# A change to a kernel

A Trainium2 kernel in Tile. Each change is traced through the code before it is run; then its result is given, and at the end why.

## The inputs

From the reference program:

~~~python
D_MODEL = 2048
BATCH = 1
SEQ = 256
DEPTH = 1
N_BRANCH = 4
BRANCH_WIDTH = D_MODEL // 4
LRU_WIDTH = BRANCH_WIDTH
LRU_BLOCKS = 8
LRU_BLOCK_DIM = LRU_WIDTH // LRU_BLOCKS
LRU_CONV = 4
LRU_C = 8.0
POOL_WIDTH = BRANCH_WIDTH
POOL_WINDOWS = (2, 4, 8, 16)
POOL_GROUPS = 4
POOL_GROUP_DIM = POOL_WIDTH // POOL_GROUPS
SCONV_WIDTH = BRANCH_WIDTH
SCONV_K = 3
ATTN_HEADS = 8
HEAD_DIM = BRANCH_WIDTH // ATTN_HEADS
ATTN_WIDTH = ATTN_HEADS * HEAD_DIM
Q_BLOCK = 128
D_FF = 4 * D_MODEL
EPS = 1e-6
IN_SIZES = (LRU_WIDTH, POOL_WIDTH, 3 * SCONV_WIDTH, 3 * ATTN_WIDTH, ATTN_HEADS, N_BRANCH * D_MODEL)
N_IN = sum(IN_SIZES)
HEAD_DIM_2 = 128
DIL_GROUPS = ((128, 1), (512, 4), (2048, 16))
HEADS_PER_DIL_GROUP = 4
N_HEADS_A = HEADS_PER_DIL_GROUP * len(DIL_GROUPS)
N_HEADS_B = 4
WIDTH_A = N_HEADS_A * HEAD_DIM_2
WIDTH_B = N_HEADS_B * HEAD_DIM_2
A_OUT = HEADS_PER_DIL_GROUP * HEAD_DIM_2
D_IN = 3 * WIDTH_A + 3 * WIDTH_B + 2 * D_MODEL
D_FF_2 = 5632
CONV_WIDTH = 3
def setup_inputs(seed=0):
    out = dict(first_inputs(seed))
    for name, value in second_inputs(seed + 1).items():
        if name != "x":
            out[name + "_2"] = value
    return out
def setup_inputs(seed=0):
    import zlib
    import numpy as np
    out = dict(_drawn_inputs(seed))
    spreads = {}
    factors = {'lru_br': 40.266, 'lru_bi': 28.859, 'q_norm_g': 4.137, 'k_norm_g': 4.253, 'conv_b_2': 8.0}
    for name, (base, spread) in spreads.items():
        noise = np.random.default_rng([zlib.crc32(name.encode()), seed]).standard_normal(out[name].shape)
        drawn = base * np.exp(spread * noise) if base else spread * noise
        out[name] = __import__('jax').numpy.asarray(drawn.astype(out[name].dtype))
    for name, factor in factors.items():
        out[name] = (out[name] * factor).astype(out[name].dtype)
    return out
~~~

## The kernel

This version passes the check below. Parts that the changes do not touch are left out, as marked.

~~~python
import math
from contextlib import ExitStack
import numpy as np
import concourse.bass as bass
import concourse.tile as tile
from concourse import mybir
from concourse._compat import with_exitstack
F32 = mybir.dt.float32
F32R = mybir.dt.float32r
AF = mybir.ActivationFunctionType
ALU = mybir.AluOpType
P = 128
SEQ = 256
# ... lines 14 to 18 left out
FF2 = 5632
C1 = [8] * 8
C2 = [8, 8, 8, 8, 6, 6]
# ... lines 22 to 29 stand in the diff
    a = w.reshape(k // (gk * P), gk, P, n // (nb * P), nb * P)
    return np.ascontiguousarray(a.transpose(3, 0, 2, 1, 4)).reshape(-1, P, gk * nb * P)
def _chunk_units(w, chunks):
# ... lines 33 to 39 left out
VEC = {}
def _vec_layout():
    o = 0
    for name, n in (
        ("norm_mix_g", 16), ("norm_mlp_g", 16), ("lru_w", 16), ("lru_b", 4), ("lru_br", 4),
        ("lru_bi", 4), ("lru_lam", 4), ("pool_scale", 4), ("sconv_w", 12), ("q_g", 1), ("k_g", 1),
        ("forget_b", 1), ("g_mix_pre_2", 16), ("g_mix_post_2", 16), ("g_ffn_pre_2", 16),
        ("g_ffn_post_2", 16), ("conv_w_2", 264), ("conv_b_2", 88),
# ... lines 48 to 51 left out
NVEC = _vec_layout()
def _pack(inp):
# ... lines 54 to 79 left out
    wr, wi = i["lru_wr"][0], i["lru_wi"][0]
# ... lines 81 to 91 left out
    def head(m, h):
# ... lines 93 to 112 left out
    vec = np.zeros((P, NVEC), np.float32)
# ... lines 114 to 137 left out
def _consts():
# ... lines 139 to 166 left out
    for g, (win, dil) in enumerate(((128, 1), (512, 4), (2048, 16))):
# ... lines 168 to 175 left out
    m[:, 256:384] = (r[None, :] > r[:, None])
    m[:, 384:512] = -(r[:, None] > r[None, :]).astype(np.float32)
    m[:, 512:640] = -1.0
# ... lines 179 to 192 stand in the diff
        pool = lambda name, **kw: ctx.enter_context(tc.tile_pool(name=name, **kw))
        self.cp = pool("cp", bufs=1)
        self.wp = pool("wp", bufs=1)
# ... lines 196 to 202 stand in the diff
        return self.gp.tile(list(shape), dt, name=f"g{self.n}", tag="g", bufs=NGRAN)
    def tmp(self, shape=(P, 2, SEQ), dt=F32, tag="t", bufs=3):
        self.n += 1
        return self.tp.tile(list(shape), dt, name=f"t{self.n}", tag=tag, bufs=bufs)
    def small(self, n=2):
        self.n += 1
        return self.tp.tile([P, n], F32, name=f"s{self.n}", tag="s", bufs=24)
    def ps(self):
        self.n += 1
        return self.pp.tile([P, 512], F32, name=f"m{self.n}", tag="m", bufs=4)
    def load(self, src):
        t = self.gran(src.shape)
        self.nc.sync.dma_start(t, src)
        return t
# ... lines 217 to 304 stand in the diff
            x = g.hl[kt]
            first, last = kt == 0, kt == g.nkt - 1
            if g.kind == "as":
                for t in range(2):
                    xh, xl = x[:, t * P:(t + 1) * P], x[:, SEQ + t * P:SEQ + (t + 1) * P]
                    o = g.ps[:, t, :]
                    nc.tensor.matmul(o, xh, hi[:, j * w:(j + 1) * w], start=first, stop=False)
                    nc.tensor.matmul(o, xh, lo[:, j * w:(j + 1) * w], start=False, stop=False)
                    nc.tensor.matmul(o, xl, hi[:, j * w:(j + 1) * w], start=False, stop=last)
                continue
            for b in range(g.nb):
                o = g.ps[:, b, :]
                h = hi[:, j * w + b * P:j * w + (b + 1) * P]
                l = lo[:, j * w + b * P:j * w + (b + 1) * P]
                if g.kind == "fold":
                    o = o[:, 0:SEQ]
                    nc.tensor.matmul(o, h, x[:, 0:SEQ], start=first, stop=False)
                    nc.tensor.matmul(o, h, x[:, SEQ:], start=False, stop=False)
                    nc.tensor.matmul(o, l, x[:, 0:SEQ], start=False, stop=last)
# ... lines 324 to 342 stand in the diff
            nc.scalar.copy(hl[:, 0:SEQ], src)
            nc.vector.tensor_tensor(hl[:, SEQ:], src, hl[:, 0:SEQ], op=ALU.subtract)
# ... lines 345 to 371 stand in the diff
        acc = st["acc"]
        ps = self.ps()
        for t in range(2):
            for h in range(2):
                nc.tensor.matmul(ps[:, 2 * t:2 * t + 2], acc[:, h, t * P:(t + 1) * P], self.ones[:, 0:2],
# ... lines 377 to 382 left out
        st["tok"] = y
        yield
        b = self.gran((P, 2, P))
# ... lines 386 to 390 left out
        row = self.gran()
        nc.scalar.copy(row[:, 0], ps2[:, 0:SEQ])
        nc.scalar.copy(row[:, 1], ps2[:, 0:SEQ])
        st["row"] = row
# ... lines 395 to 401 left out
    def prologue(self, dma):
        nc, a = self.nc, self.a
        self.vecs = self.cp.tile([P, NVEC], F32, name="vecs")
        nc.sync.dma_start(self.vecs, a["vec"])
        x = [self.gran() for _ in range(8)]
        ax = a["x"].rearrange("p (t n s) -> p t n s", n=2, s=SEQ)
        def loadx(q):
            for t in range(2 * q, 2 * q + 2):
                nc.sync.dma_start(x[t], ax[:, t])
        loadx(0)
        dma()
        base = self.cp.tile([P, a["c_base"].shape[1]], F32, name="base")
        nc.sync.dma_start(base, a["c_base"])
        loadx(1)
        loadx(2)
        dma()
        loadx(3)
        self.ident = base[:, 0:P]
        self.ones = base[:, P:2 * P]
        self.inv = base[:, 2 * P:2 * P + 16]
        self.selw = base[:, 2 * P + 16:2 * P + 160]
        self.hmask = base[:, 2 * P + 160:2 * P + 168]
        self.st1 = {}
        def prep():
            for t in range(8):
                for j in range(2):
# ... lines 428 to 444 stand in the diff
        self.xn1 = xn = []
        st = None
        self.x = [None] * 8
        qk, f, v, xs = [], [], [], []
        self.y = [[None] * 4 for _ in range(4)]
        done = {"n": 0}
        def side(gen):
            def wrapped():
                yield from gen
                done["n"] += 1
            self.side.append(wrapped())
# ... lines 456 to 464 stand in the diff
                        side(fn())
            return evac
        def evac_f(ps):
# ... lines 468 to 481 stand in the diff
            return [[(ap[g * per + j], nk) for j in range(per)] for g in range(ap.shape[0] // per)]
        lru = lambda: self.lru(xs)
# ... lines 484 to 495 stand in the diff
        self.merged = merged = []
        macc = {}
# ... lines 498 to 510 stand in the diff
                else:
                    nc.vector.tensor_tensor(g, ps[:, :, 0:SEQ], g, op=ALU.mult)
                    nc.vector.tensor_tensor(macc[j], macc[j], g, op=ALU.add)
                if k == 0 and j >= 6:
                    ax = a["x"].rearrange("p (t n s) -> p t n s", n=2, s=SEQ)
# ... lines 516 to 526 stand in the diff
        AHEAD = 2
        for j in range(8 + AHEAD):
            for k in range(4):
                if j < 8:
                    G.append(Group("ws", 2, gu[4 * j + k], xn, evac_gate(j, k)))
                jb = j - AHEAD
                if jb >= 0:
                    need = (lambda: done["n"] == NSIDE) if jb == 0 else None
                    G.append(Group("fold", 2, bu[4 * jb + k], self.y[k], evac_branch(jb, k), need))
        del G[-1:-1]
        self.st2 = {}
# ... lines 538 to 549 stand in the diff
        for t, u in enumerate(us(a["w_out"], 2, 8)):
            G.append(Group("ws", 2, u, merged, evac_out(t)))
        hid = [[] for _ in C1]
        self.st3 = {}
# ... lines 554 to 579 stand in the diff
        up = us(a["w_up"], 2, 8)
        downs, o = [], 0
        for c, n in enumerate(C1):
            row = []
            for t in range(8):
                e = P * n * 256
                row.append([(a["w_down"][o:o + e].rearrange("(p e) -> p e", p=P), n)])
                o += e
            downs.append(row)
        ui = 0
        for c in range(len(C1) + 1):
            if c < len(C1):
                for _ in range(C1[c] // 2):
                    G.append(Group("ws", 2, up[ui], u1, evac_up(c)))
                    ui += 1
            if c > 0:
                for t in range(8):
                    G.append(Group("ws", 2, downs[c - 1][t], hid[c - 1], evac_down(c - 1, t)))
        return G
    def lru(self, xs):
        nc = self.nc
        w2 = self.wlru
        lam, _ = VEC["lru_lam"][0], 0
# ... lines 603 to 606 left out
        nc.scalar.activation(e, e, AF.Exp, scale=-1.0)
        nc.scalar.activation(e, e, AF.Ln, bias=1.0)
# ... lines 609 to 613 left out
        us = []
        for i in range(2):
            x = xs[i]
            u = self.gran()
            for j in range(2):
                t = 2 * i + j
                nc.vector.tensor_scalar(u[:, j], x[:, j], self.vec("lru_w", 12 + t), self.vec("lru_b", t),
                                        op0=ALU.mult, op1=ALU.add)
                for k in range(1, 4):
                    nc.vector.scalar_tensor_tensor(u[:, j, k:], x[:, j, :SEQ - k], self.vec("lru_w", (3 - k) * 4 + t),
                                                   u[:, j, k:], op0=ALU.mult, op1=ALU.add)
                yield
            us.append(u)
        rs, gs = [], []
        for i in range(2):
            pr, pi = self.ps(), self.ps()
            for j in range(2):
                t = 2 * i + j
                nc.tensor.matmul(pr[:, j * SEQ:(j + 1) * SEQ], w2[0][:, t * P:(t + 1) * P], us[i][:, j], start=True, stop=True)
                nc.tensor.matmul(pi[:, j * SEQ:(j + 1) * SEQ], w2[1][:, t * P:(t + 1) * P], us[i][:, j], start=True, stop=True)
            yield
            r, g = self.gran(), self.gran()
            for j in range(2):
                t = 2 * i + j
                nc.scalar.activation(r[:, j], pr[:, j * SEQ:(j + 1) * SEQ], AF.Sigmoid, bias=self.vec("lru_br", t))
                nc.scalar.activation(g[:, j], pi[:, j * SEQ:(j + 1) * SEQ], AF.Sigmoid, bias=self.vec("lru_bi", t))
            nc.vector.tensor_tensor(us[i], us[i], g, op=ALU.mult)
# ... lines 641 to 643 left out
        for i in range(2):
            for j in range(2):
                t = 2 * i + j
                nc.scalar.activation(gs[i][:, j], rs[i][:, j], AF.Tanh, scale=c8[:, t:t + 1])
                nc.scalar.activation(rs[i][:, j], rs[i][:, j], AF.Exp, scale=c8[:, t:t + 1])
            yield
# ... lines 650 to 656 stand in the diff
                yield
        for i in range(2):
            nc.scalar.activation(gs[i], gs[i], AF.Sqrt)
        yield
# ... lines 661 to 667 stand in the diff
        xs[0] = xs[1] = None
    def emit_y(self, k, t, src, scale=None):
        hl = self.hl_tile()
        self.split_act(hl, src, scale)
        self.y[k][t] = hl
    def pool(self, xs, half):
        nc = self.nc
        x = xs[2 + half]
        for j in range(2):
            g = 2 * half + j
            src = x[:, j]
            s = None
            for d in range(g + 1):
                k = 1 << d
                n = self.gran((P, SEQ))
                nc.vector.tensor_tensor(n[:, k:], src[:, k:], src[:, :SEQ - k], op=ALU.add)
                nc.vector.tensor_copy(n[:, 0:k], src[:, 0:k])
                src = n
# ... lines 686 to 692 stand in the diff
            nc.vector.tensor_tensor(pl[:, 0:win - 1], e[:, 0:win - 1], x[:, j, 0:win - 1], op=ALU.subtract)
            yield
            ps = self.ps()
            nc.tensor.matmul(ps[:, 0:SEQ], self.wpool[:, g * P:(g + 1) * P], pl, start=True, stop=True)
            yield
            self.emit_y(1, g, ps[:, 0:SEQ], self.vec("pool_scale", g))
            yield
        xs[2 + half] = None
    def sconv(self, xs, half):
        nc = self.nc
        a, b, c = xs[4 + 3 * half], xs[5 + 3 * half], xs[6 + 3 * half]
        flat = [a[:, 0], a[:, 1], b[:, 0], b[:, 1], c[:, 0], c[:, 1]]
# ... lines 705 to 711 stand in the diff
            yield
            for k in (1, 2):
                nc.vector.scalar_tensor_tensor(o[:, k:], v[:, :SEQ - k], self.vec("sconv_w", (2 - k) * 4 + t),
# ... lines 715 to 721 left out
    def attn1(self, qk, f, v):
# ... lines 723 to 727 left out
        nc.vector.tensor_scalar(z, z, self.vec("forget_b"), None, op0=ALU.add)
        nc.scalar.activation(sc, z, AF.Abs)
        nc.scalar.activation(sc, sc, AF.Exp, scale=-1.0)
# ... lines 731 to 737 stand in the diff
        yield
        L, X = lx[:, 0], lx[:, 1]
        nc.vector.tensor_copy(L[0:8], sc[0:8])
# ... lines 741 to 744 left out
        ps = self.ps()
        for t in range(4):
            sq = self.tmp()
            nc.scalar.activation(sq, qk[t], AF.Square)
# ... lines 749 to 753 left out
        vv, r = self.gran(), self.gran()
# ... lines 755 to 760 left out
        nc.vector.tensor_scalar(q8, self.vec("q_g"), 0.125, None, op0=ALU.mult)
        yield
        for t in range(4):
# ... lines 764 to 769 left out
            g = q8 if t < 2 else self.vec("k_g")
            nc.vector.scalar_tensor_tensor(qk[t].rearrange("p n s -> p (n s)"), qk[t].rearrange("p n s -> p (n s)"), g,
                                           ps, op0=ALU.mult, op1=ALU.mult)
            yield
        for t in range(4):
            q, k = qk[t // 2][:, t % 2], qk[2 + t // 2][:, t % 2]
# ... lines 776 to 803 left out
            for hh in range(2):
                pt = yield from self.transp(es[hh])
# ... lines 806 to 812 left out
    def softmax(self, S, mask, scale):
# ... lines 814 to 816 left out
        for i, (lo, hi) in enumerate(((0, P), (P, 384))):
            nc.vector.tensor_tensor_reduce(out=e[:, lo:hi], in0=S[:, lo:hi], in1=mask[:, lo:hi], scale=scale,
# ... lines 819 to 822 left out
        for i, (lo, hi) in enumerate(((0, P), (P, 384))):
            nc.scalar.activation(e[:, lo:hi], e[:, lo:hi], AF.Exp, bias=ng[:, i:i + 1], accum_out=sm[:, i:i + 1])
        return e, sm
    def rowscale(self, e, r):
        for i, (lo, hi) in enumerate(((0, P), (P, 384))):
            self.nc.vector.tensor_scalar(e[:, lo:hi], e[:, lo:hi], r[:, i:i + 1], None, op0=ALU.mult)
    def transp(self, e):
        nc = self.nc
        ps = self.ps()
# ... lines 832 to 834 left out
        pt = self.gran((P, 384))
        nc.vector.tensor_copy(pt, ps[:, 0:384])
        yield
        return pt
    def pv(self, y, v, pt, first, last):
        nc = self.nc
        nc.tensor.matmul(y[:, 0:SEQ], v[:, 0], pt[:, 0:SEQ], start=first, stop=False)
        nc.tensor.matmul(y[:, P:SEQ], v[:, 1], pt[:, SEQ:384], start=False, stop=last)
    def block2(self):
        nc, a = self.nc, self.a
        G = []
        xn, st = self.xn2, self.st3
# ... lines 847 to 849 left out
        def side(gen):
            def wrapped():
                yield from gen
                done["n"] += 1
            self.side.append(wrapped())
        def us(ap, per, nk):
# ... lines 856 to 862 stand in the diff
                o = self.gran((P, 512))
                nc.scalar.activation(o, ps[:, t], AF.Copy, scale=st["tok"][:, t:t + 1])
                v.append(o)
# ... lines 866 to 874 stand in the diff
                    cur.clear()
                    return
                s = (i - 4) // 3
                if len(cur) == 1:
                    bms[s] = [self.load(a["c_bm"][4 * g + s]) for g in range(3)]
                if len(cur) == 3:
                    side(self.dil(s, list(cur), v, bms.pop(s)))
                    cur.clear()
            return evac
        vu = us(a["w2_v"], 4, 4)
        qu = us(a["w2_qk"], 2, 8)
        G.append(Group("as", 4, vu[0], xn, evac_v))
        for i in range(4):
            G.append(Group("ws", 2, qu[i], xn, evac_qk(i)))
        for i in range(1, 4):
            G.append(Group("as", 4, vu[i], xn, evac_v))
        for i in range(4, 16):
            G.append(Group("ws", 2, qu[i], xn, evac_qk(i)))
        gate, macc = {}, {}
        merged = []
# ... lines 895 to 907 stand in the diff
                else:
# ... lines 909 to 918 stand in the diff
        for j in range(8 + AHEAD):
            for k in range(2):
                if j < 8:
                    G.append(Group("ws", 2, gu[2 * j + k], xn, evac_gate(j, k)))
                jb = j - AHEAD
                if jb >= 0:
# ... lines 925 to 930 stand in the diff
        def post(src, sta, gname, then):
            yield from self.rstd(sta)
            for t in range(8):
                row = sta["row"]
                nc.vector.tensor_tensor(src[t], src[t], row, op=ALU.mult)
# ... lines 936 to 978 stand in the diff
        hid = [[] for _ in C2]
# ... lines 980 to 1013 stand in the diff
        def evac_down(c, t):
# ... lines 1015 to 1025 stand in the diff
        up = us(a["w2_up"], 2, 8)
        downs, o = [], 0
        for c, n in enumerate(C2):
            row = []
            for t in range(8):
                el = P * n * 256
                row.append([(a["w2_down"][o:o + el].rearrange("(p e) -> p e", p=P), n)])
                o += el
            downs.append(row)
        ui = 0
        for c in range(len(C2) + 1):
            if c < len(C2):
                for _ in range(C2[c]):
                    G.append(Group("ws", 2, up[ui], u2, evac_up(c, ui)))
                    ui += 1
            if c > 0:
# ... lines 1042 to 1053 stand in the diff
            return evac
        for t, u in enumerate(us(a["w2_pg"], 2, 8)):
            G.append(Group("ws", 2, u, ph, evac_pg(t)))
        return G
    def stick(self, h, qk, v):
        nc = self.nc
        q, k = qk[:, 0], qk[:, 1]
# ... lines 1061 to 1067 left out
        e, z = self.gran((P, 384)), self.gran((P, 384))
        nc.scalar.activation(e, S[:, 0:384], AF.Abs, scale=SCALE2)
        nc.scalar.activation(e, e, AF.Exp, scale=-1.0)
        nc.scalar.activation(e, e, AF.Ln, bias=1.0)
        nc.vector.tensor_scalar(z, S[:, 0:384], SCALE2, None, op0=ALU.mult)
        yield
        sp = self.gran((P, 384))
        nc.vector.scalar_tensor_tensor(e, z, 0.0, e, op0=ALU.max, op1=ALU.add)
        nc.vector.tensor_tensor(sp, e, mask, op=ALU.mult)
        nc.vector.tensor_tensor(z, z, e, op=ALU.subtract)
        yield
        ps = self.ps()
# ... lines 1080 to 1092 left out
        hl = self.hl_tile()
        self.split_act(hl, y[:, 0:SEQ])
        self.y2[1][h] = hl
    def dil(self, s, qks, v, bms):
# ... lines 1097 to 1131 left out
        for g in range(3):
            pt = yield from self.transp(es[g])
# ... lines 1134 to 1138 left out
        hl = self.hl_tile()
# ... lines 1140 to 1142 left out
def body(ctx: ExitStack, tc: tile.TileContext, a, out):
    b = Builder(tc, ctx, a, out)
    ctx.enter_context(tc.manual_schedule())
    groups = b.block1()
# ... lines 1147 to 1160 left out
~~~

## The check

Each version is built for the chip and then run in the instruction-level simulator with its race detector on. The run must end, and the outputs must be finite and agree with the reference within bounds. A version can fail by a data race, a semaphore race, a deadlock, NaN or inf, wrong values, a read of memory that it has not written, or a refusal by the build. The simulator fills memory that was never written with NaN and refuses most reads of bytes that still belong to an earlier tile. Tile gives a tile its slot at its first write; tiles of one tag take their slots in the order in which the code first writes them, while other ready work may be reordered; a deadlock over slots is found when the kernel is built.

## Change 1, to the kernel above

~~~diff
--- before.py
+++ after.py
@@ -22,8 +22,9 @@
 HD2 = 128
 SCALE2 = 1.0 / math.sqrt(HD2)
 NRAW = 3
-NSPLIT = 7
-NGRAN = 55
+NHI = 7
+NLO = 6
+NGRAN = 54
 WIDTH = 2
 def _units(w, gk, nb):
     k, n = w.shape
@@ -179,14 +180,17 @@
     c["c_stick"] = m
     return c
 class Group:
-    def __init__(self, kind, nb, units, hl, evac, need=None):
+    def __init__(self, kind, nb, units, hl, evac, need=None, pair=False):
         self.kind, self.nb, self.units, self.hl, self.evac = kind, nb, units, hl, evac
-        self.need = need
+        self.need, self.pair = need, pair
         self.nkt = sum(k for _, k in units)
+class Unit:
+    def __init__(self, ap, width):
+        self.ap, self.width = ap, width
 class Slot:
-    def __init__(self, g, u, k0, nk, gk0, first, last):
+    def __init__(self, g, u, k0, nk, gk0):
         self.g, self.u, self.k0, self.nk, self.gk0 = g, u, k0, nk, gk0
-        self.first, self.last = first, last
+        self.first = self.last = False
 class Builder:
     def __init__(self, tc, ctx, a, out):
         self.tc, self.nc, self.a, self.out = tc, tc.nc, a, out
@@ -196,7 +200,7 @@
         self.gp = pool("gp", bufs=1)
         self.tp = pool("tp", bufs=1)
         self.pp = pool("pp", bufs=1, space=bass.MemoryType.PSUM)
-        self.side = []
+        self.side, self.late = [], []
         self.n = 0
     def gran(self, shape=(P, 2, SEQ), dt=F32):
         self.n += 1
@@ -217,88 +221,95 @@
     def vec(self, name, j=0):
         o, n = VEC[name]
         return self.vecs[:, o + j:o + j + 1]
+    def slots(self, groups):
+        out, units, i = [], [], 0
+        while i < len(groups):
+            take = groups[i:i + 2] if groups[i].pair else groups[i:i + 1]
+            i += len(take)
+            lists = []
+            for g in take:
+                gk, mine = 0, []
+                for ap, nk in g.units:
+                    width = nk * g.nb * P
+                    step = -(-nk // -(-width // 1024))
+                    u = Unit(ap, width)
+                    for k in range(0, nk, step):
+                        n = min(step, nk - k)
+                        mine.append(Slot(g, u, k, n, gk))
+                        gk += n
+                    u.last = mine[-1]
+                mine[0].first = mine[-1].last = True
+                lists.append(mine)
+            for j in range(max(len(m) for m in lists)):
+                out += [m[j] for m in lists if j < len(m)]
+        for s in out:
+            if s.u not in units:
+                units.append(s.u)
+        return out, units
     def run(self, groups):
         nc = self.nc
-        slots, units = [], []
-        for g in groups:
-            gk = 0
-            ns = 0
-            for ap, nk in g.units:
-                width = nk * g.nb * P
-                parts = -(-width // 1024)
-                ui = len(units)
-                units.append((ap, width))
-                step = -(-nk // parts)
-                k = 0
-                while k < nk:
-                    n = min(step, nk - k)
-                    slots.append(Slot(g, ui, k, n, gk, ns == 0, False))
-                    ns += 1
-                    gk += n
-                    k += n
-            slots[-1].last = True
-        raws, halves = {}, {}
-        st = {"dma": 0, "split": 0}
+        slots, units = self.slots(groups)
+        st = {"dma": 0, "hi": 0, "lo": 0}
         def dma():
-            u = st["dma"]
-            if u >= len(units):
+            if st["dma"] == len(units):
                 return
-            ap, width = units[u]
-            t = self.wp.tile([P, width], F32, name=f"wr{u}", tag="raw", bufs=NRAW)
-            nc.sync.dma_start(t, ap)
-            raws[u] = t
+            u = units[st["dma"]]
             st["dma"] += 1
-        def split():
-            i = st["split"]
-            if i >= len(slots):
+            self.n += 1
+            u.t = self.wp.tile([P, u.width], F32, name=f"wr{self.n}", tag="raw", bufs=NRAW)
+            nc.sync.dma_start(u.t, u.ap)
+        def hi():
+            if st["hi"] == len(slots):
                 return
-            s = slots[i]
+            s = slots[st["hi"]]
+            st["hi"] += 1
             w = s.g.nb * P
-            src = raws[s.u][:, s.k0 * w:(s.k0 + s.nk) * w]
-            hi = self.wp.tile([P, s.nk * w], F32R, name=f"wh{i}", tag="hi", bufs=NSPLIT)
-            lo = self.wp.tile([P, s.nk * w], F32R, name=f"wl{i}", tag="lo", bufs=NSPLIT)
-            nc.scalar.copy(hi, src)
-            nc.vector.tensor_tensor(lo, src, hi, op=ALU.subtract)
-            halves[i] = (hi, lo)
-            st["split"] += 1
-            if i + 1 == len(slots) or slots[i + 1].u != s.u:
-                del raws[s.u]
+            s.src = s.u.t[:, s.k0 * w:(s.k0 + s.nk) * w]
+            self.n += 1
+            s.hi = self.wp.tile([P, s.nk * w], F32R, name=f"wh{self.n}", tag="hi", bufs=NHI)
+            nc.scalar.copy(s.hi, s.src)
+        def lo():
+            if st["lo"] == len(slots):
+                return
+            s = slots[st["lo"]]
+            st["lo"] += 1
+            w = s.g.nb * P
+            self.n += 1
+            s.lo = self.wp.tile([P, s.nk * w], F32R, name=f"wl{self.n}", tag="lo", bufs=NLO)
+            nc.vector.tensor_tensor(s.lo, s.src, s.hi, op=ALU.subtract)
+            if s.u.last is s:
                 dma()
-        self.units = units
-        for pre in self.prologue(dma):
-            pass
+        self.prologue(dma)
         while st["dma"] < NRAW:
             dma()
-        for _ in range(NSPLIT - 1):
-            split()
+        hi()
+        for i in range(NHI - 1):
+            if st["hi"] < NHI - 1:
+                hi()
+            if st["lo"] < NLO - 1:
+                lo()
             self.pump()
-            self.pump()
-        prev = None
-        for i, s in enumerate(slots):
+        ended = []
+        for s in slots:
             g = s.g
-            if s.first and g.need:
-                while not g.need():
-                    self.pump_one()
-            hls = g.hl
-            while len(hls) < s.gk0 + s.nk:
-                self.pump_one()
+            while len(g.hl) < s.gk0 + s.nk or (s.first and g.need and not g.need()):
+                assert self.late or self.side
+                self.pump()
             if s.first:
                 self.n += 1
                 g.ps = self.pp.tile([P, 2, 512], F32, name=f"mm{self.n}", tag="mm", bufs=2)
-            self.matmuls(s, halves.pop(i))
-            if s.first and prev is not None:
-                prev.evac(prev.ps)
-                prev.ps = None
-            if s.last:
-                prev = g
+            self.matmuls(s)
+            new = [e for e in (x.evac(x.ps) for x in ended) if self.step(e)]
             self.pump()
-            split()
-        prev.evac(prev.ps)
-        while self.side:
-            self.pump_one()
-    def matmuls(self, s, hl):
-        nc, g = self.nc, s.g
-        hi, lo = hl
+            hi()
+            lo()
+            self.late += [e for e in new if self.step(e)]
+            ended = [g] if s.last else []
+        self.late += [e.evac(e.ps) for e in ended]
+        while self.late or self.side:
+            self.pump()
+    def matmuls(self, s):
+        nc, g, hi, lo = self.nc, s.g, s.hi, s.lo
         w = g.nb * P
         for j in range(s.nk):
             kt = s.gk0 + j
@@ -324,19 +335,17 @@
                 else:
                     nc.tensor.matmul(o, h, x, start=first, stop=False)
                     nc.tensor.matmul(o[:, SEQ:], l, x[:, 0:SEQ], start=False, stop=last)
-    def pump_one(self, k=0):
-        g = self.side[k]
+    def step(self, g):
         try:
             next(g)
             return True
         except StopIteration:
-            del self.side[k]
             return False
     def pump(self):
-        k = 0
-        for _ in range(WIDTH):
-            if k < len(self.side):
-                k += self.pump_one(k)
+        self.late = [g for g in self.late if self.step(g)]
+        head = self.side[:WIDTH]
+        keep = [g for g in head if self.step(g)]
+        self.side = keep + self.side[len(head):]
     def split_act(self, hl, src, scale=None):
         nc = self.nc
         if scale is None:
@@ -345,27 +354,46 @@
         else:
             nc.scalar.activation(hl[:, 0:SEQ], src, AF.Copy, scale=scale)
             nc.vector.scalar_tensor_tensor(hl[:, SEQ:], src, scale, hl[:, 0:SEQ], op0=ALU.mult, op1=ALU.subtract)
+    def split_to(self, lst, srcs):
+        nc = self.nc
+        hls = []
+        for src, g in srcs:
+            hl = self.hl_tile()
+            if g is None:
+                nc.scalar.copy(hl[:, 0:SEQ], src)
+            else:
+                nc.scalar.activation(hl[:, 0:SEQ], src, AF.Copy, scale=g)
+            hls.append(hl)
+        yield
+        for (src, g), hl in zip(srcs, hls):
+            if g is None:
+                nc.vector.tensor_tensor(hl[:, SEQ:], src, hl[:, 0:SEQ], op=ALU.subtract)
+            else:
+                nc.vector.scalar_tensor_tensor(hl[:, SEQ:], src, g, hl[:, 0:SEQ], op0=ALU.mult, op1=ALU.subtract)
+            lst.append(hl)
     def hl_tile(self):
         return self.gran((P, 2 * SEQ), F32R)
     def sum_ps(self, ps, dst, nb=2):
         nc = self.nc
         t = self.tmp()
         nc.scalar.copy(t[:, 0:nb], ps[:, 0:nb, SEQ:])
+        yield
         nc.vector.tensor_tensor(dst, ps[:, 0:nb, 0:SEQ], t[:, 0:nb], op=ALU.add)
     def add_ps(self, ps, acc):
         nc = self.nc
         t = self.tmp()
         nc.scalar.copy(t, ps[:, :, SEQ:])
+        yield
         nc.vector.tensor_tensor(acc, acc, t, op=ALU.add)
         nc.vector.tensor_tensor(acc, acc, ps[:, :, 0:SEQ], op=ALU.add)
     def sq_acc(self, st, src):
         nc = self.nc
+        t = self.gran() if st.get("acc") is None else self.tmp()
+        nc.scalar.activation(t, src, AF.Square)
+        yield
         if st.get("acc") is None:
-            st["acc"] = self.gran()
-            nc.scalar.activation(st["acc"], src, AF.Square)
+            st["acc"] = t
         else:
-            t = self.tmp()
-            nc.scalar.activation(t, src, AF.Square)
             nc.vector.tensor_tensor(st["acc"], st["acc"], t, op=ALU.add)
     def rstd(self, st):
         nc = self.nc
@@ -428,17 +456,17 @@
                     hl = self.hl_tile()
                     self.split_act(hl, x[t][:, j], self.vec("norm_mix_g", 2 * t + j))
                     self.xn1.append(hl)
-                self.sq_acc(self.st1, x[t])
-                yield
+                yield
+            for t in range(8):
+                yield from self.sq_acc(self.st1, x[t])
             yield from self.rstd(self.st1)
             x.clear()
         self.side.append(prep())
-        yield
     def normed(self, st, ps, dst, nb=2):
-        self.sum_ps(ps, dst, nb)
+        yield from self.sum_ps(ps, dst, nb)
+        while "row" not in st:
+            yield
         self.nc.vector.tensor_tensor(dst, dst, st["row"][:, 0:nb], op=ALU.mult)
-    def need_row(self, st):
-        return lambda: "row" in st
     def block1(self):
         nc, a = self.nc, self.a
         G = []
@@ -456,9 +484,7 @@
         def proj(lst, starts):
             def evac(ps):
                 t = self.gran()
-                while "row" not in self.st1:
-                    self.pump_one()
-                self.normed(self.st1, ps, t)
+                yield from self.normed(self.st1, ps, t)
                 lst.append(t)
                 for n, fn in starts:
                     if len(lst) == n:
@@ -468,14 +494,16 @@
             t = self.gran()
             self.selt = [self.load(a["c_selt"][:, i * 512:(i + 1) * 512]) for i in range(2)]
             self.caus = self.load(a["c_caus"])
-            self.normed(self.st1, ps, t[:, 0:1], 1)
+            yield from self.normed(self.st1, ps, t[:, 0:1], 1)
             f.append(t)
+            side(self.attn1(qk, f, v))
         def evac_v(ps):
+            while "tok" not in self.st1:
+                yield
             for t in range(2):
                 o = self.gran((P, 512))
                 nc.scalar.activation(o, ps[:, t], AF.Copy, scale=self.st1["tok"][:, t:t + 1])
                 v.append(o)
-            side(self.attn1(qk, f, v))
             self.wlru = [self.load(a["w_lru"][:, i * 512:(i + 1) * 512]) for i in range(2)]
             self.wpool = self.load(a["w_pool"])
         def us(ap, per, nk):
@@ -484,12 +512,12 @@
         starts = [(2, lru)] + [(3 + g // 2, (lambda g=g: self.pool(xs, g, g + 1))) for g in (1, 3)]
         starts = [(2, lru), (3, lambda: self.pool(xs, 0)), (4, lambda: self.pool(xs, 1))]
         starts += [(7, lambda: self.sconv(xs, 0)), (10, lambda: self.sconv(xs, 1))]
+        for u in us(a["w_v"], 4, 4):
+            G.append(Group("as", 4, u, xn, evac_v))
         for u in us(a["w_qk"], 2, 8):
             G.append(Group("ws", 2, u, xn, proj(qk, [])))
         for u in us(a["w_f"], 1, 16):
             G.append(Group("ws", 1, u, xn, evac_f))
-        for u in us(a["w_v"], 4, 4):
-            G.append(Group("as", 4, u, xn, evac_v))
         for u in us(a["w_xs"], 2, 8):
             G.append(Group("ws", 2, u, xn, proj(xs, starts)))
         gate = {}
@@ -498,13 +526,14 @@
         def evac_gate(j, k):
             def evac(ps):
                 t = self.gran()
-                self.normed(self.st1, ps, t)
+                yield from self.normed(self.st1, ps, t)
                 gate[j, k] = t
             return evac
         def evac_branch(j, k):
             def evac(ps):
                 g = gate.pop((j, k))
                 nc.scalar.activation(g, g, AF.Sigmoid)
+                yield
                 if k == 0:
                     macc[j] = self.gran()
                     nc.vector.tensor_tensor(macc[j], ps[:, :, 0:SEQ], g, op=ALU.mult)
@@ -516,11 +545,9 @@
                     for q in range(4 * j - 24, 4 * j - 20):
                         self.x[q] = self.load(ax[:, q])
                 if k == 3:
+                    yield
                     m = macc.pop(j)
-                    for b in range(2):
-                        hl = self.hl_tile()
-                        self.split_act(hl, m[:, b])
-                        merged.append(hl)
+                    yield from self.split_to(merged, [(m[:, b], None) for b in range(2)])
             return evac
         NSIDE = 6
         gu, bu = us(a["w_gate"], 2, 8), us(a["w_branch"], 1, 4)
@@ -538,12 +565,10 @@
         u1 = []
         def evac_out(t):
             def evac(ps):
-                self.add_ps(ps, self.x[t])
-                for b in range(2):
-                    hl = self.hl_tile()
-                    self.split_act(hl, self.x[t][:, b], self.vec("norm_mlp_g", 2 * t + b))
-                    u1.append(hl)
-                self.sq_acc(self.st2, self.x[t])
+                yield from self.add_ps(ps, self.x[t])
+                yield
+                yield from self.split_to(u1, [(self.x[t][:, b], self.vec("norm_mlp_g", 2 * t + b)) for b in range(2)])
+                yield from self.sq_acc(self.st2, self.x[t])
                 if t == 7:
                     self.side.append(self.rstd(self.st2))
             return evac
@@ -554,26 +579,19 @@
         self.xn2 = []
         def evac_up(c):
             def evac(ps):
-                while "row" not in self.st2:
-                    self.pump_one()
-                s = self.tmp()
-                self.normed(self.st2, ps, s)
-                h = self.tmp()
+                s, h = self.tmp(tag="v", bufs=4), self.tmp(tag="v", bufs=4)
+                yield from self.normed(self.st2, ps, s)
                 nc.vector.scalar_tensor_tensor(h, s, 0.0, s, op0=ALU.max, op1=ALU.mult)
-                for b in range(2):
-                    hl = self.hl_tile()
-                    self.split_act(hl, h[:, b])
-                    hid[c].append(hl)
+                yield
+                yield from self.split_to(hid[c], [(h[:, b], None) for b in range(2)])
             return evac
         def evac_down(c, t):
             def evac(ps):
-                self.add_ps(ps, self.x[t])
+                yield from self.add_ps(ps, self.x[t])
                 if c == len(C1) - 1:
-                    for b in range(2):
-                        hl = self.hl_tile()
-                        self.split_act(hl, self.x[t][:, b], self.vec("g_mix_pre_2", 2 * t + b))
-                        self.xn2.append(hl)
-                    self.sq_acc(self.st3, self.x[t])
+                    yield
+                    yield from self.split_to(self.xn2, [(self.x[t][:, b], self.vec("g_mix_pre_2", 2 * t + b)) for b in range(2)])
+                    yield from self.sq_acc(self.st3, self.x[t])
                     if t == 7:
                         self.side.append(self.rstd(self.st3))
             return evac
@@ -650,7 +668,7 @@
         for i in range(2):
             for j in range(2):
                 th = gs[i][:, j]
-                d = self.tmp((P, SEQ), tag="h", bufs=2)
+                d = self.tmp((P, SEQ), tag="h", bufs=3)
                 nc.vector.tensor_scalar(d, th, -1.0, 1.0, op0=ALU.mult, op1=ALU.add)
                 nc.vector.reciprocal(d, d)
                 nc.vector.scalar_tensor_tensor(th, th, -2.0, d, op0=ALU.mult, op1=ALU.mult)
@@ -661,7 +679,7 @@
         for i in range(2):
             nc.vector.tensor_tensor(us[i], us[i], gs[i], op=ALU.mult)
             for j in range(2):
-                h = self.tmp((P, SEQ), tag="h", bufs=2)
+                h = self.tmp((P, SEQ), tag="h", bufs=3)
                 nc.vector.tensor_tensor_scan(h, rs[i][:, j], us[i][:, j], 0.0, op0=ALU.mult, op1=ALU.add)
                 self.emit_y(0, 2 * i + j, h)
                 yield
@@ -686,7 +704,7 @@
                 if d % 2:
                     yield
             win = 2 << g
-            pl = self.tmp((P, SEQ), tag="h", bufs=2)
+            pl = self.tmp((P, SEQ), tag="h", bufs=3)
             nc.vector.scalar_tensor_tensor(pl, src, 1.0 / win, x[:, j], op0=ALU.mult, op1=ALU.subtract)
             e = self.small(16)
             nc.vector.tensor_tensor(e[:, 0:win - 1], src[:, 0:win - 1], self.inv[:, 0:win - 1], op=ALU.mult)
@@ -705,7 +723,7 @@
         for j in range(2):
             t = 2 * half + j
             gb, gc, xc = flat[3 * j:3 * j + 3]
-            v = self.tmp((P, SEQ), tag="h", bufs=2)
+            v = self.tmp((P, SEQ), tag="h", bufs=3)
             o = self.gran((P, SEQ))
             nc.vector.tensor_tensor(v, gc, xc, op=ALU.mult)
             nc.vector.tensor_scalar(o, v, self.vec("sconv_w", 8 + t), None, op0=ALU.mult)
@@ -731,7 +749,7 @@
         nc.scalar.activation(sc, sc, AF.Ln, bias=1.0)
         nc.vector.scalar_tensor_tensor(z, z, 0.0, sc, op0=ALU.min, op1=ALU.subtract)
         lx = self.gran()
-        one = self.tmp((P, SEQ), tag="h", bufs=2)
+        one = self.tmp((P, SEQ), tag="h", bufs=3)
         nc.vector.memset(one, 1.0)
         nc.vector.tensor_tensor_scan(sc, one, z, 0.0, op0=ALU.mult, op1=ALU.add)
         nc.vector.memset(lx, 0.0)
@@ -856,7 +874,7 @@
             return [[(ap[g * per + j], nk) for j in range(per)] for g in range(ap.shape[0] // per)]
         def evac_v(ps):
             while "tok" not in st:
-                self.pump_one()
+                yield
             if not v:
                 self.stick_c = [self.load(a["c_stick"][:, 0:512]), self.load(a["c_stick"][:, 512:640])]
             for t in range(2):
@@ -866,9 +884,7 @@
         def evac_qk(i):
             def evac(ps):
                 t = self.gran()
-                while "row" not in st:
-                    self.pump_one()
-                self.normed(st, ps, t)
+                yield from self.normed(st, ps, t)
                 cur.append(t)
                 if i < 4:
                     side(self.stick(i, t, v))
@@ -895,13 +911,14 @@
         def evac_gate(j, k):
             def evac(ps):
                 t = self.gran()
-                self.normed(st, ps, t)
+                yield from self.normed(st, ps, t)
                 gate[j, k] = t
             return evac
         def evac_branch(j, k):
             def evac(ps):
                 g = gate.pop((j, k))
                 nc.scalar.activation(g, g, AF.Sigmoid)
+                yield
                 if k == 0:
                     macc[j] = self.gran()
                     nc.vector.tensor_tensor(macc[j], ps[:, :, 0:SEQ], g, op=ALU.mult)
@@ -909,10 +926,8 @@
                     nc.vector.tensor_tensor(g, ps[:, :, 0:SEQ], g, op=ALU.mult)
                     m = macc.pop(j)
                     nc.vector.tensor_tensor(m, m, g, op=ALU.add)
-                    for b in range(2):
-                        hl = self.hl_tile()
-                        self.split_act(hl, m[:, b])
-                        merged.append(hl)
+                    yield
+                    yield from self.split_to(merged, [(m[:, b], None) for b in range(2)])
             return evac
         AHEAD = 4
         gu, bu = us(a["w2_gate"], 2, 8), us(a["w2_branch"], 1, 4)
@@ -925,6 +940,12 @@
                     need = (lambda: done["n"] == 8) if jb == 0 else None
                     G.append(Group("fold", 2, bu[2 * jb + k], self.y2[k], evac_branch(jb, k), need))
         mix = [None] * 8
+        raw = {}
+        def load_p(t, lst):
+            if t == 4:
+                raw["p"] = self.load(a["p"].rearrange("p (n s) -> p n s", n=2))
+            if t == 6:
+                yield from self.split_to(lst, [(raw["p"][:, b], None) for b in range(2)])
         st4, st5, st6 = {}, {}, {}
         u2, ph = [], []
         e = [None] * 8
@@ -936,43 +957,34 @@
                 for b in range(2):
                     nc.vector.scalar_tensor_tensor(self.x[t][:, b], src[t][:, b], self.vec(gname, 2 * t + b),
                                                    self.x[t][:, b], op0=ALU.mult, op1=ALU.add)
-                then(t)
-                yield
+                yield
+                yield from then(t)
         def then_ffn(t):
-            for b in range(2):
-                hl = self.hl_tile()
-                self.split_act(hl, self.x[t][:, b], self.vec("g_ffn_pre_2", 2 * t + b))
-                u2.append(hl)
-            self.sq_acc(st5, self.x[t])
+            yield from self.split_to(u2, [(self.x[t][:, b], self.vec("g_ffn_pre_2", 2 * t + b)) for b in range(2)])
         def mixpost():
             yield from post(mix, st4, "g_mix_post_2", then_ffn)
             mix.clear()
+            for t in range(8):
+                yield from self.sq_acc(st5, self.x[t])
             yield from self.rstd(st5)
         def evac_out(t):
             def evac(ps):
                 mix[t] = self.gran()
-                self.sum_ps(ps, mix[t])
-                self.sq_acc(st4, mix[t])
-                if t == 4:
-                    e[0] = self.load(a["p"].rearrange("p (n s) -> p n s", n=2))
-                if t == 6:
-                    split_p(e[0])
+                yield from self.sum_ps(ps, mix[t])
+                yield
+                yield from self.sq_acc(st4, mix[t])
+                yield from load_p(t, pt)
                 if t == 7:
                     self.side.append(mixpost())
             return evac
         for t, u in enumerate(us(a["w2_out"], 2, 8)):
             G.append(Group("ws", 2, u, merged, evac_out(t)))
-        pt = []
+        pt, pt2 = [], []
         def evac_ple(t):
             def evac(ps):
                 e[t] = self.gran()
-                self.sum_ps(ps, e[t])
-            return evac
-        def split_p(raw):
-            for b in range(2):
-                hl = self.hl_tile()
-                self.split_act(hl, raw[:, b])
-                pt.append(hl)
+                yield from self.sum_ps(ps, e[t])
+            return evac
         pu = us(a["w2_ple"], 1, 2)
         for t in range(4):
             G.append(Group("ws", 2, pu[t], pt, evac_ple(t)))
@@ -980,34 +992,35 @@
         f = [None] * 8
         def evac_up(c, i):
             def evac(ps):
-                while "row" not in st5:
-                    self.pump_one()
-                s = self.tmp()
-                self.normed(st5, ps, s)
-                v2 = self.tmp()
+                s, v2 = self.tmp(tag="v", bufs=4), self.tmp(tag="v", bufs=4)
+                yield from self.normed(st5, ps, s)
+                yield
+                w = lambda b, k: self.vec("conv_w_2", (2 * i + b) * 3 + k)
                 for b in range(2):
-                    w = lambda k: self.vec("conv_w_2", (2 * i + b) * 3 + k)
-                    nc.scalar.activation(v2[:, b], s[:, b], AF.Identity, scale=w(2), bias=self.vec("conv_b_2", 2 * i + b))
+                    nc.scalar.activation(v2[:, b], s[:, b], AF.Identity, scale=w(b, 2),
+                                         bias=self.vec("conv_b_2", 2 * i + b))
+                yield
+                for b in range(2):
                     for k in (1, 2):
-                        nc.vector.scalar_tensor_tensor(v2[:, b, k:], s[:, b, :SEQ - k], w(2 - k), v2[:, b, k:],
+                        nc.vector.scalar_tensor_tensor(v2[:, b, k:], s[:, b, :SEQ - k], w(b, 2 - k), v2[:, b, k:],
                                                        op0=ALU.mult, op1=ALU.add)
                 gt, val = v2[:, 0], v2[:, 1]
-                t = self.tmp((P, SEQ), tag="h", bufs=2)
+                yield
+                t = self.tmp((P, SEQ), tag="h", bufs=3)
                 nc.scalar.activation(t, gt, AF.Square)
+                yield
                 nc.vector.tensor_scalar(t, t, 0.044715, 1.0, op0=ALU.mult, op1=ALU.add)
                 nc.vector.tensor_tensor(t, t, gt, op=ALU.mult)
+                nc.vector.tensor_tensor(val, val, gt, op=ALU.mult)
+                yield
                 nc.scalar.activation(t, t, AF.Sigmoid, scale=2.0 * math.sqrt(2.0 / math.pi))
-                nc.vector.tensor_tensor(val, val, gt, op=ALU.mult)
+                yield
                 nc.vector.tensor_tensor(t, t, val, op=ALU.mult)
-                hl = self.hl_tile()
-                self.split_act(hl, t)
-                hid[c].append(hl)
+                yield
+                yield from self.split_to(hid[c], [(t, None)])
             return evac
         def then_ple(t):
-            for b in range(2):
-                hl = self.hl_tile()
-                self.split_act(hl, self.x[t][:, b])
-                ph.append(hl)
+            yield from self.split_to(ph, [(self.x[t][:, b], None) for b in range(2)])
         def ffnpost():
             yield from post(f, st6, "g_ffn_post_2", then_ple)
             f.clear()
@@ -1015,11 +1028,13 @@
             def evac(ps):
                 if c == 0:
                     f[t] = self.gran()
-                    self.sum_ps(ps, f[t])
+                    yield from self.sum_ps(ps, f[t])
                 else:
-                    self.add_ps(ps, f[t])
+                    yield from self.add_ps(ps, f[t])
                 if c == len(C2) - 1:
-                    self.sq_acc(st6, f[t])
+                    yield
+                    yield from self.sq_acc(st6, f[t])
+                    yield from load_p(t, pt2)
                     if t == 7:
                         self.side.append(ffnpost())
             return evac
@@ -1042,12 +1057,13 @@
                 for t in range(8):
                     G.append(Group("ws", 2, downs[c - 1][t], hid[c - 1], evac_down(c - 1, t)))
         for t in range(4, 8):
-            G.append(Group("ws", 2, pu[t], pt, evac_ple(t)))
+            G.append(Group("ws", 2, pu[t], pt2, evac_ple(t)))
         def evac_pg(t):
             def evac(ps):
-                s = self.tmp()
-                self.sum_ps(ps, s)
+                s = self.tmp(tag="v", bufs=4)
+                yield from self.sum_ps(ps, s)
                 nc.scalar.activation(s, s, AF.Sigmoid)
+                yield
                 nc.vector.tensor_tensor(s, s, e[t], op=ALU.mult)
                 nc.vector.tensor_tensor(self.x[t], self.x[t], s, op=ALU.add)
                 nc.sync.dma_start(self.out.rearrange("p (t n s) -> p t n s", n=2, s=SEQ)[:, t], self.x[t])
~~~

### Trace

1. Hunks in order.
- `NSPLIT = 7` becomes `NHI = 7`, `NLO = 6`; `NGRAN` goes from 55 to 54.
- `Unit` is added; `pair` is added to `Group`.
- `slots()` builds slots; `run` issues `dma`, `hi`, `lo` separately and treats each evacuation as a generator, through `ended`, `new`, `late` (PSUM tag "mm", bufs=2).
- `step`/`pump` replace `pump_one`.
- `split_to`, `sum_ps`, `add_ps`, `sq_acc`, `normed` become generators.
- `prep` does its squares after all splits.
- Block 1: the v group goes first, and `attn1` starts in `evac_f`.
- Up evacuations use a new tag "v", bufs=4; tag "h" goes from 2 to 3.
- Block 2: `load_p` is added, with lists `pt` and `pt2`; `then_ffn` loses its squares.

2. Space, in bytes per partition. g: 54 × 2048 = 110592. raw: 3 × 8192 = 24576. hi: 7 × 4096 = 28672. lo: 6 × 4096 = 24576. t: 6144. v: 4 × 2048 = 8192. h: 3072. s: 24 × 64 = 1536 at 16 columns. `vecs`: the printed entries total 499 columns, 1996 bytes. `base`: 424 columns, 1696 bytes, as far as its slices show. The sum is 211052. The Trainium skill's SBUF page gives about 208 KiB. It fits by about 1,800 bytes, unless an unseen tile adds more. PSUM is 2 × 2 banks plus 4, still 8.

3. Weight pipeline. Before the main loop, `hi()` runs once and the loop stops at hi = 6, lo = 5. The trip at slot 0 multiplies, then writes hi[6] and lo[5]. Matmul i therefore finds hi[i] and lo[i] written. Tile hi[7] reuses hi[0] and is written after matmul 1; lo[6] reuses lo[0] and is also written after matmul 1. Does `hi()` find `s.u.t`? Each `lo` that ends a unit calls `dma()`. With one-slot units, hi[i] follows lo[i-2], so i-1 units are finished and units to i+1 have been loaded. This closes at `if s.u.last is s: dma()`.

4. PSUM reuse in "mm". Group n+2 takes group n's slot. The evacuation of n takes one step in `new = [...]` and a second after `lo()`, both in the first trip of n+1. `sum_ps` and `add_ps` copy in step 1 and finish reading in step 2; branch evacuations run sigmoid, then multiply from `ps` in step 2. `normed` waits for the row only after `sum_ps`. Even one-slot fold groups finish reading before group n+2 writes.

5. The exception is `evac_v`, which waits for "tok" before reading. The v group has 8 slots. Six pumps precede it, and its eight trips bring the count to 14. `prep` uses pumps 1-8 for splits and 9-16 for squares; 17 enters `rstd`. With no hidden yield, tok exists at 17 and pump 18, in qk0's last trip, reads `ps`. With one hidden yield it is pump 19, just after qk1's first matmul is written. Is that a cycle? The evacuation needs tok, whose PE matmuls were written at pump 17, ahead of qk1. ScalarE's evacuation needs nothing from qk1, so there is no cycle. In block 2, `rstd(st3)` starts in trip 4 of the 8-slot v group, so tok arrives earlier.

6. List order. Could a new evacuation overtake a waiting one and append first? A new one takes its second step after `pump()`, so if the side work sets "row" in that very pump, it passes `while "row" not in st` before older ones in `late`. Let r be the `rstd` step that sets row; r is at least 2.
- qk: row at pump 16+r, qk1 new at pump 23, so the clash needs r = 7.
- st2: `rstd` step 1 is four trips after the last out group, up1 is new at trip 9, so the clash needs r = 6.
- st3: row comes during the v group when r is small.
- st5: call P0 the pump that appends u2's 16th entry and starts square 0. P8 is `rstd` step 1, row at P(7+r). Up0 is new at P2, up1 at P6, up2 at P10, up3 at P14. The clash needs r = 3.

7. With r = 3, up2 would run a step ahead of up0 and up1 and put its tile first in `hid[0]`, giving wrong values. One yield before row is printed; lines 377-382 and 386-390 are left out. Zero hidden yields (r = 2) or two (r = 4) keep the order. This stays a risk that the printed lines do not decide.

8. Tag "v" during that wait. For r = 2, s0, s1 and s2 are live at P10. At P11 v2_0 takes the fourth slot, and v2_1 waits for s0. The last reader of s0 is up0's `scalar_tensor_tensor` at P12 on VectorE, needing only v2_0. The `lo` before it needs a hi from the previous trip, ahead of v2_1 on ScalarE. So s0 is released. Tag "h": the fourth t waits for t0's final subtract on VectorE, which needs a ScalarE copy placed earlier. No cycle appears.

9. Granules. In block 2's up/down phase: x 8, u2 16, f 8, e 4, row 1, hid 8 + 8, totalling 53. The old early `pt` made 55, the old `NGRAN`; now `pt` dies after `ple` 3 and `pt2` is made in the last down chunk. So 54 suffices there. Attention's peak is partly left out and cannot be totalled.

10. Can the new assert trip? `ended` is outside `late` while a slot waits. Ple0 needs `pt` from out6, already in `late`. Ple4 needs `pt2` from down6, likewise. Up0's last slot needs u1's final pair; out7 appends it on its fourth step, one trip before. Merged's last pair is appended before w_out0's fourth slot. `need` counts side generators whose inputs came from earlier groups. `attn1` starts in `evac_f`, after the v and qk evacuations in order, so its lists are filled. `evac_v` loads `wlru` and `wpool` before xs starts `lru`.

11. Values. `sq_acc` sets `st["acc"] = t` only after its yield; could another square see None meanwhile? Group evacuations are four trips apart, and side loops are sequential, so no. `w(b, k)` uses the same columns as before. `add_ps` reads `acc` and `ps` in its second step, in group order. The ScalarE and VectorE operands keep legal memories; no DMA touches PSUM.

12. Weighing. No certain fault is met. The main risk is the append order of `hid[0]` at st5's row, wrong only if exactly one yield is hidden; next is the unseen granule peak. The riskiest new access is the deferred read of `ps` in `evac_v`, closed by tok's matmuls preceding qk1's. The forecast is a pass, with moderate doubt.

Verdict before the run: it passes the check (chance of passing: 66 in 100).

### Result

The version passed the check.

## Why change 1 passed

A near version deadlocked:

~~~text
DeadlockException: Deadlock detected!
Tile g3532_21949 (needed by I-21950, InstTensorCopy from kernel.py::363) is waiting for a slot of tag 'g' of pool 'gp' (bufs=54); all of that tag's slots are held by g2990_18574, g2991_18576, g3004_18634, g3010_18653, g3020_18688, g3027_18708, g3028_18710, g3029_18717, g3030_18719, g3032_18743, g3034_18746, g3035_18748, g3039_18762, g3040_18764, g3041_18787, g3042_18789, g3045_18800, g3046_18802, g3047_18825, g3048_18827, g3052_18840, g3053_18842, g3096_19086, g3226_19966, g3242_20073, g3258_20180, g3274_20287, g3290_20394, g3306_20501, g3320_20582, g3325_20613, g3330_20638, g3338_20690, g3343 [cut]
[cut]
~~~

From that version to this one:

~~~diff
--- before.py
+++ after.py
@@ -941,4 +941,10 @@
                     G.append(Group("fold", 2, bu[2 * jb + k], self.y2[k], evac_branch(jb, k), need))
         mix = [None] * 8
+        raw = {}
+        def load_p(t, lst):
+            if t == 4:
+                raw["p"] = self.load(a["p"].rearrange("p (n s) -> p n s", n=2))
+            if t == 6:
+                yield from self.split_to(lst, [(raw["p"][:, b], None) for b in range(2)])
         st4, st5, st6 = {}, {}, {}
         u2, ph = [], []
@@ -968,8 +974,5 @@
                 yield
                 yield from self.sq_acc(st4, mix[t])
-                if t == 4:
-                    e[0] = self.load(a["p"].rearrange("p (n s) -> p n s", n=2))
-                if t == 6:
-                    yield from self.split_to(pt, [(e[0][:, b], None) for b in range(2)])
+                yield from load_p(t, pt)
                 if t == 7:
                     self.side.append(mixpost())
@@ -977,5 +980,5 @@
         for t, u in enumerate(us(a["w2_out"], 2, 8)):
             G.append(Group("ws", 2, u, merged, evac_out(t)))
-        pt = []
+        pt, pt2 = [], []
         def evac_ple(t):
             def evac(ps):
@@ -1032,4 +1035,5 @@
                     yield
                     yield from self.sq_acc(st6, f[t])
+                    yield from load_p(t, pt2)
                     if t == 7:
                         self.side.append(ffnpost())
@@ -1054,5 +1058,5 @@
                     G.append(Group("ws", 2, downs[c - 1][t], hid[c - 1], evac_down(c - 1, t)))
         for t in range(4, 8):
-            G.append(Group("ws", 2, pu[t], pt, evac_ple(t)))
+            G.append(Group("ws", 2, pu[t], pt2, evac_ple(t)))
         def evac_pg(t):
             def evac(ps):
~~~

The version could most easily have broken on slots of tag 'g'. While block 2 runs its up and down groups, the granules live at the peak are x 8, u2 16, f 8, e 4, row 1 and two hid chunks of 8 (`C2 = [8, 8, 8, 8, 6, 6]`). That is 53, under `NGRAN = 54`.

In the near version one list `pt` fed both `Group("ws", 2, pu[t], pt, evac_ple(t))` loops. Its two tiles were split once, at t == 6 of the output projection, and had to live until ple 4 to 7, after all the down groups. That makes 55. Its message fits: tile g3532_21949 waits for a slot of 'g' with bufs=54, all held. The holder list is cut; that the first pair, g2990_18574 and g2991_18576, is `pt` is only likely.

Here `yield from load_p(t, pt2)` reloads and resplits `p` in the last down chunk, when u2 is no longer read. The second loop reads `pt2`, so `pt` ends with ple 3. The kernel before the change kept `pt` alive but had `NGRAN = 55`, which protected it.

The deciding rules come from the task's statement, that a tile takes its slot at first write and that slot deadlocks are found at build, and from the message.

On a chip. No chip run of this version is shown, and a pass in the simulator leaves that open.

The trace in hindsight. The forecast was right. Step 9 decided it: its 53, and 55 with the early `pt`, recount correctly and match the near version's deadlock at 54.

Step 11 is false in "Group evacuations are four trips apart". A down group of the last chunk is one unit, of width 2048 in block 1 and 1536 in block 2, so it has two slots and evacuations come two trips apart. Its conclusion still holds: each first square sets `st["acc"]` one trip before the next evacuation tests it.

Steps 6 and 7 rested on yields in left-out lines of `rstd`; the pass shows that no harmful reordering of `hid[0]` occurred in this build. The pass also settles the unseen attention granule peak, the unseen tiles in step 2's space sum, and step 5's deferred read, for the simulator.

To carry over. When a change lowers a tag's `bufs`, add up the tiles live at the busiest phase, counting any small tile made early and read again after that phase; reloading it later can be what makes the lower count fit.
